# A change to a kernel

A Trainium2 kernel in Tile for eight cores. Each change is traced through the code before it is run; then its result is given, and at the end why.

## The inputs

From the reference program:

~~~python
D_MODEL = 1024
BATCH = 1
SEQ = 512
DEPTH = 1
CHUNK = 64
HEAD_DIM = 64
Q_BLOCK = 128
A_HEADS = 4
A_QK = A_HEADS * 2 * HEAD_DIM
A_WIDTH = A_HEADS * 2 * HEAD_DIM
B_HEADS = 8
B_KV_HEADS = 2
B_WINDOW_CHUNKS = 2
B_WIDTH = B_HEADS * HEAD_DIM
B_KV = B_KV_HEADS * HEAD_DIM
C_HEADS = 8
C_LEFT_CHUNKS = 8
C_WIDTH = C_HEADS * HEAD_DIM
C_MAX_REL = 256
C_REL_SIZE = C_MAX_REL + CHUNK
T5_BUCKETS = 32
T5_MAX_DIST = 128
D_FF = 2816
CONV_W = 3
N_BRANCHES = 3
EPS = 1e-6
NEG_INF = -1e30
IN_SIZES = [A_QK, A_QK, A_WIDTH, B_WIDTH, B_KV, B_KV, C_WIDTH, C_WIDTH, C_WIDTH]
IN_COLS = sum(IN_SIZES)
SPLIT_POINTS = [int(v) for v in np.cumsum(IN_SIZES)[:-1]]
kernel_name = "hybrid_gated_streaming_encoder"
_drawn_inputs = setup_float32
def setup_float32(seed: int = 0) -> dict:
    key = jax.random.key(0)
    ks = jax.random.split(key, 24)
    def nrm(k, shape, scale):
        return jax.random.normal(k, shape, jnp.float32) * scale
    return {
        'x': nrm(ks[0], (BATCH, SEQ, D_MODEL), 1.0),
        'w_in': nrm(ks[1], (DEPTH, D_MODEL, IN_COLS), D_MODEL ** -0.5),
        'lambda_q1': nrm(ks[2], (DEPTH, HEAD_DIM), 0.1),
        'lambda_k1': nrm(ks[3], (DEPTH, HEAD_DIM), 0.1),
        'lambda_q2': nrm(ks[4], (DEPTH, HEAD_DIM), 0.1),
        'lambda_k2': nrm(ks[5], (DEPTH, HEAD_DIM), 0.1),
        'subln_g': 1.0 + nrm(ks[6], (DEPTH, 2 * HEAD_DIM), 0.02),
        't5_table': nrm(ks[7], (T5_BUCKETS, A_HEADS + B_HEADS), 0.5),
        'sinks': nrm(ks[8], (DEPTH, B_HEADS), 0.5),
        'c_rel_table': nrm(ks[9], (DEPTH, C_REL_SIZE, C_HEADS), 0.5),
        'w_proj_a': nrm(ks[10], (DEPTH, A_WIDTH, D_MODEL), A_WIDTH ** -0.5),
        'w_proj_b': nrm(ks[11], (DEPTH, B_WIDTH, D_MODEL), B_WIDTH ** -0.5),
        'w_proj_c': nrm(ks[12], (DEPTH, C_WIDTH, D_MODEL), C_WIDTH ** -0.5),
        'w_gate': nrm(ks[13], (DEPTH, D_MODEL, N_BRANCHES * D_MODEL), D_MODEL ** -0.5),
        'b_gate': nrm(ks[14], (DEPTH, N_BRANCHES * D_MODEL), 0.1),
        'w_out': nrm(ks[15], (DEPTH, D_MODEL, D_MODEL), D_MODEL ** -0.5),
        'g_pre_mix': 1.0 + nrm(ks[16], (DEPTH, D_MODEL), 0.02),
        'g_post_mix': 1.0 + nrm(ks[17], (DEPTH, D_MODEL), 0.02),
        'g_pre_ffn': 1.0 + nrm(ks[18], (DEPTH, D_MODEL), 0.02),
        'g_post_ffn': 1.0 + nrm(ks[19], (DEPTH, D_MODEL), 0.02),
        'w_ffn_up': nrm(ks[20], (DEPTH, D_MODEL, 2 * D_FF), D_MODEL ** -0.5),
        'conv_w': nrm(ks[21], (DEPTH, CONV_W, 2 * D_FF), CONV_W ** -0.5),
        'conv_b': nrm(ks[22], (DEPTH, 2 * D_FF), 0.02),
        'w_ffn_down': nrm(ks[23], (DEPTH, D_FF, D_MODEL), D_FF ** -0.5),
    }
def setup_float32(seed=0):
    import zlib
    import numpy as np
    out = dict(_drawn_inputs(seed))
    spreads = {}
    factors = {'subln_g': 3.289,
     'sinks': 64.0,
     'g_post_mix': 3.477,
     'g_pre_ffn': 3.493,
     'g_post_ffn': 17.39,
     'conv_b': 3.564}
    for name, (base, spread) in spreads.items():
        noise = np.random.default_rng([zlib.crc32(name.encode()), seed]).standard_normal(out[name].shape)
        drawn = base * np.exp(spread * noise) if base else spread * noise
        out[name] = __import__('jax').numpy.asarray(drawn.astype(out[name].dtype))
    for name, factor in factors.items():
        out[name] = (out[name] * factor).astype(out[name].dtype)
    return out
def setup_inputs():
    return {k: jnp.asarray(v).astype(jnp.bfloat16) for k, v in setup_float32(0).items()}
~~~

## The kernel

This version passes the check below.

~~~python
import numpy as np
import ml_dtypes
import concourse.bass as bass
from concourse import mybir
BF = mybir.dt.bfloat16
F32 = mybir.dt.float32
AF = mybir.ActivationFunctionType
OP = mybir.AluOpType
GROUPS = [list(range(8))]
NEG = -1e30
def input_shard_spec():
    return {"w_ffn_down": (None, ("core_a", "core_b", "hbm"), None)}
def _consts():
    ident = np.eye(128, dtype=np.float32)
    anti = ident[::-1].copy()
    p = np.arange(128)
    quarter = (p[:, None] % 32 == p[None, :] % 32).astype(np.float32) / 1024.0
    mats = np.concatenate([ident, anti, quarter], axis=1).astype(ml_dtypes.bfloat16)
    rel = np.arange(640) - 511
    n = np.abs(rel)
    large = 8 + sum((n >= b).astype(np.int64) for b in (12, 16, 23, 32, 46, 64, 91))
    bucket = np.where(rel > 0, 16, 0) + np.where(n < 8, n, large)
    onehot = (np.arange(32)[:, None] == bucket[None, :]).astype(np.float32)
    table = np.zeros((2, 64, 1792), dtype=np.float32)
    table[0, :32, 0:640] = onehot
    table[0, :32, 640:1024] = onehot[:, 256:640]
    table[1, :32, 1408:1792] = onehot[:, 256:640]
    table[1, :, 1024:1088] = np.eye(64)
    table[1, 0, 1088:1343] = 1.0
    table[1, 63, 1343:1408] = 1.0
    onehot = table.reshape(2, 64 * 1792).astype(ml_dtypes.bfloat16)
    sel = np.zeros((8, 4, 128), dtype=np.float32)
    sel[:4, 0, :] = 1.0
    sel[4:, 0, :64] = 1.0
    sel[:4, 1, :] = -1.0
    sel[4:, 1, 64:] = 1.0
    sel[:4, 2, :] = 1.0
    sel[4:, 3, :] = 1.0
    expand = np.zeros((12, 3, 128), dtype=np.float32)
    for g in range(3):
        for q in range(4):
            expand[4 * g + q, g, 32 * q : 32 * q + 32] = 1.0
    return mats, onehot, expand.reshape(12, 384).astype(ml_dtypes.bfloat16), sel.reshape(8, 512).astype(ml_dtypes.bfloat16)
def kernel(tc, ins, outs):
    nc = tc.nc
    mats_np, onehot_np, expand_np, sel_np = _consts()
    expand_d = nc.inline_tensor(expand_np, name="c_expand")
    mats_d = nc.inline_tensor(mats_np, name="c_mats")
    onehot_d = nc.inline_tensor(onehot_np, name="c_onehot")
    sel_d = nc.inline_tensor(sel_np, name="c_sel")
    ps = nc.sync.partition_id()
    pg = nc.gpsimd.partition_id()
    pa = nc.scalar.partition_id()
    w_in, w_gate = ins["w_in"][0], ins["w_gate"][0]
    x, out = ins["x"][0], outs[0][0]
    with (
        tc.sbuf_pool(name="keep", bufs=1) as kp,
        tc.sbuf_pool(name="work", bufs=2) as wp,
        tc.psum_pool(name="banks", bufs=8) as pp,
    ):
        def keep(name, shape, dt=BF, tag=None):
            return kp.tile(shape, dt, name=name, tag=tag or name)
        def bank():
            return pp.tile([128, 512], F32, name="bank", tag="bank")
        def tbank():
            return pp.tile([128, 1024], BF, name="tbank", tag="bank")
        xt = [keep(f"xt{h}", [128, 2, 1024], tag=f"xd{h}") for h in range(2)]
        mats = keep("mats", [128, 384])
        ident, anti, quart_b = mats[:, 0:128], mats[:, 128:256], mats[:, 256:384]
        rows = keep("rows", [4, 128])
        grow1 = keep("grow1", [1, 1024], tag="wg")
        grow_b = keep("grow_b", [128, 1024], tag="wu")
        ones = keep("ones", [1, 128])
        xn = [keep(f"xn{h}", [32, 1024]) for h in range(2)]
        crows = keep("crows", [24, 128])
        warm = keep("warm", [128, 512])
        t5 = keep("t5", [32, 9])
        btab = keep("btab", [64, 1792])
        crel = keep("crel", [64, 5, 2])
        sel = keep("sel", [128, 4, 128])
        lamr = keep("lamr", [128, 4, 64])
        sink_b = keep("sink_b", [128, 1])
        base = ps * 128 + (ps // 4) * 1792
        wq = keep("wq", [128, 8, 128])
        wk = keep("wk", [128, 8, 128])
        wqkb = keep("wqkb", [128, 8, 128])
        wv = keep("wv", [128, 8, 192])
        wg = keep("wg", [128, 8, 3, 128])
        wpa = keep("wpa", [128, 4, 128])
        wpc = keep("wpc", [128, 4, 128])
        wpb = keep("wpb", [64, 8, 128])
        cw = ins["conv_w"][0]
        cb = ins["conv_b"][0:1, :]
        wo = keep("wo", [128, 8, 1024])
        expand = keep("expand", [12, 3, 128])
        grow_in = keep("grow_in", [12, 256])
        xr = [keep(f"xr{h}", [128, 256]) for h in range(2)]
        wu = keep("wu", [128, 8, 704])
        wd = keep("wd", [128, 3, 1024])
        def conv_loads():
            for g in range(2):
                s0 = ps * 352 + 2816 * g
                r0 = 12 * g
                for j in range(3):
                    nc.sync.dma_start(
                        crows[r0 + 2 * j : r0 + 2 * j + 2, :],
                        cw[j, bass.ds(s0, 256)].rearrange("(m c) -> m c", c=128),
                    )
                nc.sync.dma_start(crows[r0 + 6 : r0 + 9, 0:96], cw[:, bass.ds(s0 + 256, 96)])
                nc.sync.dma_start(
                    crows[r0 + 9 : r0 + 11, :], cb[0, bass.ds(s0, 256)].rearrange("(m c) -> m c", c=128)
                )
                nc.sync.dma_start(crows[r0 + 11 : r0 + 12, 0:96], cb[:, bass.ds(s0 + 256, 96)])
        def load_cols(dst, src, start, n):
            nc.sync.dma_start(dst, src[:, bass.ds(start, n)].rearrange("(k p) c -> p k c", p=128))
        def first_loads():
            nc.vector.memset(warm[:], 0.0)
            nc.vector.memset(ones[:], 1.0)
            nc.vector.memset(crows[:], 0.0)
            nc.gpsimd.memset(nhalf[:], -0.5)
            for a in range(2):
                nc.sync.dma_start(xt[0][:, a, :], x[128 * a : 128 * a + 128, :])
            nc.scalar.dma_start(grow1[:], ins["g_pre_mix"][:, :])
            nc.scalar.dma_start(mats[:], mats_d[:, :])
            nc.scalar.dma_start(
                btab[:], onehot_d[bass.ds(pa // 4, 1), :].rearrange("o (p c) -> (o p) c", p=64)
            )
            nc.gpsimd.dma_start(
                crel[:], ins["c_rel_table"][0][:, bass.ds(pg % 4 * 2, 2)].rearrange("(j p) h -> p j h", p=64)
            )
            nc.gpsimd.dma_start(t5[:], ins["t5_table"][:, bass.ds(pg % 4, 9)])
            load_cols(wq[:], w_in, base, 128)
            load_cols(wk[:], w_in, base + 512, 128)
            nc.sync.dma_start(xt[1][:], x[256:512, :].rearrange("(a p) d -> p a d", p=128))
        def qkb_loads():
            load_cols(wqkb[:, :, 0:64], w_in, ps * 64 + 1536, 64)
            load_cols(wqkb[:, :, 64:128], w_in, (ps // 4) * 64 + 2048, 64)
        def sel_loads():
            nc.gpsimd.dma_start(sel[:], sel_d[bass.ds(pg, 1), :].to_broadcast([128, 512]))
            nc.gpsimd.dma_start(sink_b[:], ins["sinks"][0:1, bass.ds(pg, 1)].to_broadcast([128, 1]))
        def lam_loads():
            for j, nm in enumerate(("lambda_q1", "lambda_k1", "lambda_q2", "lambda_k2")):
                nc.gpsimd.dma_start(lamr[:, j, :], ins[nm][0:1, :].to_broadcast([128, 64]))
        def row_loads():
            nc.gpsimd.dma_start(
                rows[0:3, :], ins["b_gate"][0].rearrange("(b c) -> b c", c=1024)[:, bass.ds(pg * 128, 128)]
            )
            nc.gpsimd.dma_start(rows[3:4, :], ins["subln_g"][:, :])
        def second_loads():
            load_cols(wv[:, :, 0:128], w_in, base + 1024, 128)
            load_cols(wv[:, :, 128:192], w_in, (ps // 4) * 64 + 2176, 64)
            for b in range(3):
                load_cols(wg[:, :, b, :], w_gate, ps * 128 + 1024 * b, 128)
            for dst, nm, rowp in ((wpb, "w_proj_b", 64), (wpa, "w_proj_a", 128), (wpc, "w_proj_c", 128)):
                nc.sync.dma_start(
                    dst[:], ins[nm][0][:, bass.ds(ps * 128, 128)].rearrange("(k p) c -> p k c", p=rowp)
                )
            nc.sync.dma_start(expand[:], expand_d[:, :].rearrange("r (g p) -> r g p", g=3))
            for j, nm in enumerate(("g_post_mix", "g_pre_ffn", "g_post_ffn")):
                nc.sync.dma_start(grow_in[4 * j : 4 * j + 4, :], ins[nm][0].rearrange("(q c) -> q c", c=256))
            nc.sync.dma_start(wo[:], ins["w_out"][0].rearrange("(k p) c -> p k c", p=128))
            conv_loads()
            for h in range(2):
                xsrc = x[bass.ds(ps * 16 + 256 * h, 16), :]
                nc.sync.dma_start(
                    xn[h][:],
                    bass.AP(xsrc.tensor, xsrc.offset, [[128 * 1024, 2], [1024, 16], [1, 1024]]),
                )
            for g in range(2):
                load_cols(wu[:, :, 352 * g : 352 * g + 352], ins["w_ffn_up"][0], ps * 352 + 2816 * g, 352)
        def wd_loads():
            nc.gpsimd.dma_start(wd[:, 0:2, :], ins["w_ffn_down"][0][0:256, :].rearrange("(m p) c -> p m c", p=128))
            nc.gpsimd.dma_start(wd[0:96, 2, :], ins["w_ffn_down"][0][256:352, :])
        grow = {nm: keep("row_" + nm, [128, 256]) for nm in ("g_post_mix", "g_pre_ffn", "g_post_ffn")}
        def expand_rows():
            for j, nm in enumerate(("g_post_mix", "g_pre_ffn", "g_post_ffn")):
                pb = bank()
                nc.tensor.matmul(pb[:, 0:256], expand[:, j, :], grow_in[:], start=True, stop=True)
                nc.scalar.activation(grow[nm][:], pb[:, 0:256], AF.Copy, scale=0.5 if j == 0 else 1.0)
        yac = [keep(f"yac{h}", [128, 8, 256]) for h in range(2)]
        ybr = [keep(f"ybr{h}", [64, 8, 256]) for h in range(2)]
        mixr = [keep(f"mixr{h}", [128, 8, 32]) for h in range(2)]
        u2r = [keep(f"u2r{h}", [128, 8, 256]) for h in range(2)]
        dnr = [keep(f"dnr{h}", [128, 8, 256]) for h in range(2)]
        fin = [keep(f"fin{h}", [128, 8, 256]) for h in range(2)]
        shared = [t[:] for pair in (yac, ybr, mixr, u2r, dnr, fin) for t in pair]
        sel_f = keep("sel_f", [128, 2], F32)
        is_a, is_c = sel_f[:, 0:1], sel_f[:, 1:2]
        sink_f = keep("sink_f", [128, 1], F32)
        quart = keep("quart", [128, 128], F32)
        cols = keep("cols", [128, 4], F32)
        ccol = keep("ccol", [128, 24], F32)
        diag = keep("diag", [128, 3, 128])
        nhalf = keep("nhalf", [128, 2], F32)
        hs = [[keep(f"hs{g}{m}", [128, 514]) for m in range(3)] for g in range(2)]
        def late_consts():
            nc.vector.tensor_copy(quart[:], quart_b)
            for g in range(2):
                for m in range(3):
                    nc.gpsimd.memset(hs[g][m][:, 0:2], 0.0)
        def rsqrt(dst, src, eps):
            if eps:
                nc.vector.tensor_scalar(dst, src, eps, None, OP.add)
            nc.gpsimd.tensor_tensor(dst, dst, nhalf[:, 0 : dst.shape[-1]], OP.pow)
        def run(*gens):
            live = list(gens)
            while live:
                for g in list(live):
                    try:
                        next(g)
                    except StopIteration:
                        live.remove(g)
        def warm_up(n):
            pb = bank()
            for _ in range(n):
                nc.tensor.matmul(pb[:, :], warm[:, 0:128], warm[:], start=True, stop=True)
        ut = [keep(f"ut{h}", [128, 8, 256]) for h in range(2)]
        xss = {}
        xgs = {}
        def g_bcast():
            for j in range(2):
                pb = bank()
                nc.tensor.matmul(pb[:], ones[:], grow1[:, 512 * j : 512 * j + 512], start=True, stop=True)
                nc.vector.tensor_copy(grow_b[:, 512 * j : 512 * j + 512], pb[:])
        def x_stats(h):
            ss = wp.tile([128, 2], F32, name="xss")
            for a in range(2):
                ja = wp.tile([128, 1024], BF, name="junka", tag="pt")
                nc.scalar.activation(ja[:], xt[h][:, a, :], AF.Square, scale=1.0 / 32.0, accum_out=ss[:, a : a + 1])
                nc.gpsimd.tensor_scalar(ss[:, a : a + 1], ss[:, a : a + 1], 1e-6, None, OP.add)
                nc.gpsimd.tensor_tensor(ss[:, a : a + 1], ss[:, a : a + 1], nhalf[:, 0:1], OP.pow)
            xss[h] = ss
        def x_g(h):
            xgs[h] = []
            for a in range(2):
                nc.vector.tensor_tensor(xt[h][:, a, :], xt[h][:, a, :], grow_b[:], OP.mult)
        xs_t = {}
        def x_scale(h):
            for a in range(2):
                xs = wp.tile([128, 1024], BF, name="xs")
                nc.vector.tensor_scalar(xs[:], xt[h][:, a, :], xss[h][:, a : a + 1], None, OP.mult)
                xs_t[h, a] = xs
        def prep_x(h):
            for a in range(2):
                xs = xs_t[h, a]
                sl = slice(128 * a, 128 * a + 128)
                for g in range(2):
                    tb = tbank()
                    for k in range(4):
                        nc.tensor.transpose(
                            tb[:, 128 * k : 128 * k + 128], xs[:, 512 * g + 128 * k : 512 * g + 128 * k + 128], ident
                        )
                    dst = ut[h][:, 4 * g : 4 * g + 4, sl]
                    src = tb[:, 0:512].rearrange("p (k t) -> p k t", k=4)
                    (nc.scalar.copy if g == 0 else nc.vector.tensor_copy)(dst, src)
                yield
        m_ac = [keep(f"m_ac{m}", [128, 512], BF) for m in range(2)]
        m_b = keep("m_b", [128, 256], BF)
        gall = keep("gall", [2, 640], tag="wd")
        gall_b = keep("gall_b", [1, 384])
        hank = keep("hank", [128, 1280])
        def bias_a():
            eye = btab[:, 1024:1088]
            mm = nc.tensor.matmul
            lo, hi, hb = bank(), bank(), bank()
            c = lambda j: crel[:, j, :]
            ta = t5[:, 0:1].to_broadcast([32, 2])
            mm(lo[0:2, :], ta, btab[0:32, 0:512], start=True, stop=False)
            mm(lo[0:2, 0:255], c(0), btab[:, 1088:1343], start=False, stop=False)
            for j in range(4):
                mm(lo[0:2, 255 + 64 * j : 319 + 64 * j], c(j), eye, start=False, stop=False)
            mm(lo[0:2, 511:512], c(4), eye[:, 0:1], start=False, stop=True)
            mm(hi[0:2, 0:128], ta, btab[0:32, 512:640], start=True, stop=False)
            mm(hi[0:2, 0:63], c(4), eye[:, 1:64], start=False, stop=False)
            mm(hi[0:2, 63:128], c(4), btab[:, 1343:1408], start=False, stop=True)
            mm(hb[0:1, 0:384], t5[:, 4:5], btab[0:32, 640:1024], start=True, stop=False)
            mm(hb[0:1, 0:384], t5[:, 8:9], btab[0:32, 1408:1792], start=False, stop=True)
            nc.scalar.copy(gall[:, 512:640], hi[0:2, 0:128])
            nc.vector.tensor_copy(gall[:, 0:512], lo[0:2, :])
            nc.scalar.copy(gall_b[:], hb[0:1, 0:384])
        def bias_b():
            for m in range(3):
                n = 512 if m < 2 else 256
                src = gall[m : m + 1, 0:128] if m < 2 else gall_b[:, 0:128]
                src = bass.AP(src.tensor, src.offset, [list(src.ap[0]), [1, 128], [1, n]])
                nc.sync.dma_start(hank[:, 512 * m : 512 * m + n], src)
        def bias_c(m):
            n = 512 if m < 2 else 256
            pb = bank()
            nc.tensor.matmul(pb[:, 0:n], anti, hank[:, 512 * m : 512 * m + n], start=True, stop=True)
            dst = m_ac[m] if m < 2 else m_b
            nc.scalar.copy(dst[:], pb[:, 0:n])
            if m < 2:
                nc.vector.memset(m_ac[m][0:64, 448:512], NEG)
            else:
                nc.vector.memset(m_b[0:64, 0:64], NEG)
                nc.vector.memset(m_b[0:64, 192:256], NEG)
                nc.vector.memset(m_b[64:128, 0:128], NEG)
        qt = keep("qt", [128, 512])
        kt = keep("kt", [128, 512])
        qb = keep("qb", [64, 512])
        kb = keep("kb", [64, 512])
        v0 = keep("v0", [128, 4, 128])
        v1 = keep("v1", [128, 4, 128])
        vb = keep("vb", [128, 4, 64])
        a1 = keep("a1", [128, 128])
        gcol = keep("gcol", [128, 1], F32)
        dots = keep("dots", [128, 2], F32)
        ee = keep("lamexp", [128, 2], F32)
        def sel_prep():
            nc.vector.tensor_copy(sel_f[:, 0:1], sel[:, 2, 0:1])
            nc.vector.tensor_copy(sel_f[:, 1:2], sel[:, 3, 0:1])
            nc.vector.tensor_copy(sink_f[:], sink_b[:])
        def lam_dots():
            junk = keep("lamjunk", [128, 64], F32)
            for j in range(2):
                nc.vector.tensor_tensor_reduce(
                    junk[:], lamr[:, 2 * j, :], lamr[:, 2 * j + 1, :], 1.0, 0.0, OP.mult, OP.add, dots[:, j : j + 1]
                )
            nc.scalar.activation(ee[:], dots[:], AF.Exp)
        def lam_prep():
            lam = keep("lam", [128, 1], F32)
            nc.vector.tensor_tensor(lam[:], ee[:, 0:1], ee[:, 1:2], OP.subtract)
            nc.vector.tensor_scalar(lam[:], lam[:], 0.2, None, OP.add)
            nc.vector.tensor_scalar(lam[:], lam[:], is_a, is_c, OP.mult, OP.add)
            nc.vector.tensor_scalar(a1[:], sel[:, 1, :], lam[:], None, OP.mult)
        def col_prep():
            tp = tbank()
            nc.tensor.transpose(tp[:, 0:4], rows[:], ident[0:4, 0:4])
            nc.vector.tensor_copy(cols[:], tp[:, 0:4])
            nc.vector.tensor_scalar(gcol[:], cols[:, 3:4], 0.8, is_a, OP.mult, OP.mult)
            nc.vector.tensor_scalar(gcol[:], gcol[:], is_c, None, OP.add)
            nc.vector.tensor_scalar(cols[:, 0:3], cols[:, 0:3], 0.5, None, OP.mult)
        def conv_prep():
            tp = tbank()
            nc.tensor.transpose(tp[:, 0:24], crows[:], ident[0:24, 0:24])
            nc.vector.tensor_copy(ccol[:], tp[:, 0:24])
        def diag_prep():
            for j in range(3):
                nc.vector.tensor_scalar(diag[:, j, :], ident, ccol[:, 6 + j : 7 + j], None, OP.mult)
        def in_qk(h):
            sl = slice(256 * h, 256 * h + 256)
            for wt, kind in ((wq, "q"), (wk, "k"), (wqkb, "b")):
                pb = bank()
                for k in range(8):
                    nc.tensor.matmul(pb[:, 0:256], wt[:, k, :], ut[h][:, k, :], start=k == 0, stop=k == 7)
                if kind == "q":
                    nc.scalar.activation(qt[:, sl], pb[:, 0:256], AF.Copy, scale=0.125)
                elif kind == "k":
                    (nc.scalar.copy if h else nc.vector.tensor_copy)(kt[:, sl], pb[:, 0:256])
                else:
                    nc.scalar.activation(qb[:, sl], pb[0:64, 0:256], AF.Copy, scale=0.125)
                    (nc.scalar.copy if h else nc.vector.tensor_copy)(kb[:, sl], pb[64:128, 0:256])
                yield
        def in_v(h):
            for a in range(2):
                t = 2 * h + a
                pb = bank()
                for k in range(8):
                    nc.tensor.matmul(
                        pb[:, 0:192], ut[h][:, k, 128 * a : 128 * a + 128], wv[:, k, :], start=k == 0, stop=k == 7
                    )
                nc.vector.tensor_tensor(v0[:, t, :], pb[:, 0:128], sel[:, 0, :], OP.mult)
                nc.vector.tensor_tensor(v1[:, t, :], pb[:, 0:128], a1[:], OP.mult)
                nc.vector.tensor_copy(vb[:, t, :], pb[:, 128:192])
                yield
        ysa = [keep(f"ysa{h}", [128, 256]) for h in range(2)]
        ysb = [keep(f"ysb{h}", [64, 256]) for h in range(2)]
        att = [{}, {}]
        def spans(t):
            n = 128 * (t + 1)
            nb = 128 if t == 0 else 256
            return [(0, n), (512, n), (1024, nb)], 128 * t + 128 - nb
        def att_start(h):
            st = att[h]
            st["mx"] = wp.tile([128, 6], F32, name="mx")
            st["ng"] = wp.tile([128, 6], F32, name="ng")
            st["sm"] = wp.tile([128, 8], F32, name="sm")
            st["rc"] = wp.tile([128, 6], F32, name="rc")
            st["sp"] = [wp.tile([128, 1280], F32, name="sp") for _ in range(2)]
            st["pr"] = [wp.tile([128, 1280], BF, name="pr") for _ in range(2)]
            st["pt"] = [None, None]
        def score(h, a, m):
            st = att[h]
            t = 2 * h + a
            q0 = 128 * t
            sps, kb0 = spans(t)
            o, w = sps[m]
            sb = bank()
            if m < 2:
                r = slice(64 * m, 64 * m + 64)
                nc.tensor.matmul(sb[:, 0:w], qt[r, q0 : q0 + 128], kt[r, 0:w], start=True, stop=True)
                bias = m_ac[m][:, 512 - w : 512]
                init = -3.0e38
            else:
                nc.tensor.matmul(sb[:, 0:w], qb[:, q0 : q0 + 128], kb[:, kb0 : kb0 + w], start=True, stop=True)
                bias = m_b[:, 256 - w : 256]
                init = sink_f[:]
            c = 3 * a + m
            nc.vector.tensor_tensor_reduce(
                st["sp"][a][:, o : o + w], sb[:, 0:w], bias, 1.0, init, OP.add, OP.max, st["mx"][:, c : c + 1]
            )
            nc.vector.tensor_scalar(st["ng"][:, c : c + 1], st["mx"][:, c : c + 1], -1.0, None, OP.mult)
        def expo(h, a, m):
            st = att[h]
            sm = st["sm"]
            c = 3 * a + m
            o, w = spans(2 * h + a)[0][m]
            nc.scalar.activation(
                st["pr"][a][:, o : o + w],
                st["sp"][a][:, o : o + w],
                AF.Exp,
                bias=st["ng"][:, c : c + 1],
                accum_out=sm[:, c : c + 1],
            )
            if m == 2:
                nc.scalar.activation(sm[:, 6 + a : 7 + a], sink_f[:], AF.Exp, bias=st["ng"][:, c : c + 1])
        def recips(h):
            st = att[h]
            sm = st["sm"]
            for a in range(2):
                nc.vector.tensor_tensor(
                    sm[:, 3 * a + 2 : 3 * a + 3], sm[:, 3 * a + 2 : 3 * a + 3], sm[:, 6 + a : 7 + a], OP.add
                )
            nc.vector.reciprocal(st["rc"][:], sm[:, 0:6])
        def p_trans(h, a, m, eng):
            st = att[h]
            t = 2 * h + a
            if st["pt"][a] is None:
                st["pt"][a] = wp.tile([128, 10, 128], BF, name="pt", tag="pt")
            n = t + 1 if m < 2 else (1 if t == 0 else 2)
            tb = tbank()
            for j in range(n):
                nc.tensor.transpose(
                    tb[:, 128 * j : 128 * j + 128],
                    st["pr"][a][:, 512 * m + 128 * j : 512 * m + 128 * j + 128],
                    ident,
                )
            src = tb[:, 0 : 128 * n].rearrange("p (k t) -> p k t", t=128)
            (nc.scalar.copy if eng else nc.vector.tensor_copy)(st["pt"][a][:, 4 * m : 4 * m + n, :], src)
        def p_v(h):
            st = att[h]
            ys = wp.tile([128, 2, 128], F32, name="ys")
            yn = wp.tile([128, 2, 192], BF, name="yn")
            ss = wp.tile([128, 2], F32, name="yss")
            junk = wp.tile([128, 128], F32, name="yj")
            for a in range(2):
                t = 2 * h + a
                nk = t + 1
                nj = 1 if t == 0 else 2
                kb0 = spans(t)[1] // 128
                pt = st["pt"][a]
                rc = st["rc"]
                ob = bank()
                for m, vt in ((0, v0), (1, v1)):
                    for j in range(nk):
                        nc.tensor.matmul(
                            ob[:, 128 * m : 128 * m + 128],
                            pt[:, 4 * m + j, :],
                            vt[:, j, :],
                            start=j == 0,
                            stop=j == nk - 1,
                        )
                ob2 = bank()
                for j in range(nj):
                    nc.tensor.matmul(
                        ob2[:, 0:64], pt[:, 8 + j, :], vb[:, kb0 + j, :], start=j == 0, stop=j == nj - 1
                    )
                nc.vector.tensor_scalar(ys[:, a, :], ob[:, 0:128], rc[:, 3 * a : 3 * a + 1], None, OP.mult)
                nc.vector.scalar_tensor_tensor(
                    ys[:, a, :], ob[:, 128:256], rc[:, 3 * a + 1 : 3 * a + 2], ys[:, a, :], OP.mult, OP.add
                )
                nc.scalar.activation(yn[:, a, 128:192], ob2[:, 0:64], AF.Copy, scale=rc[:, 3 * a + 2 : 3 * a + 3])
                nc.vector.tensor_tensor_reduce(
                    junk[:], ys[:, a, :], ys[:, a, :], 1.0 / 128.0, 1e-5, OP.mult, OP.add, ss[:, a : a + 1]
                )
                yield
            rsqrt(ss[:], ss[:], None)
            st["yn"] = yn
            yield
            nc.vector.tensor_scalar(ss[:], ss[:], is_a, is_c, OP.mult, OP.add)
            for a in range(2):
                nc.vector.tensor_scalar(yn[:, a, 0:128], ys[:, a, :], ss[:, a : a + 1], None, OP.mult)
            st["yn"] = yn
        def y_out(h):
            yn = att[h]["yn"]
            tb = tbank()
            for a in range(2):
                nc.tensor.transpose(tb[0:64, 128 * a : 128 * a + 128], yn[:, a, 128:192], ident)
            nc.scalar.copy(ysb[h][:], tb[0:64, 0:256])
            tb = tbank()
            for a in range(2):
                nc.tensor.transpose(tb[:, 128 * a : 128 * a + 128], yn[:, a, 0:128], ident)
            nc.vector.tensor_scalar(ysa[h][:], tb[:, 0:256], gcol[:], None, OP.mult)
        th = [keep(f"th{h}", [128, 3, 256], F32, tag=("btab", "hank")[h]) for h in range(2)]
        def gates(h):
            for b in (1, 0, 2):
                pb = bank()
                for k in range(8):
                    nc.tensor.matmul(pb[:, 0:256], wg[:, k, b, :], ut[h][:, k, :], start=k == 0, stop=k == 7)
                nc.scalar.activation(th[h][:, b, :], pb[:, 0:256], AF.Tanh, scale=0.5, bias=cols[:, b : b + 1])
                yield
        mixs = [keep(f"mixs{h}", [128, 256]) for h in range(2)]
        def proj_mix(h):
            parts = {}
            for b, wt, rhs, nk, o in ((1, wpb, ybr, 8, 0), (0, wpa, yac, 4, 0), (2, wpc, yac, 4, 4)):
                pb = bank()
                for k in range(nk):
                    nc.tensor.matmul(pb[:, 0:256], wt[:, k, :], rhs[h][:, o + k, :], start=k == 0, stop=k == nk - 1)
                pm = wp.tile([128, 256], F32, name=f"pm{b}")
                nc.vector.scalar_tensor_tensor(pm[:], th[h][:, b, :], 1.0, pb[:, 0:256], OP.add, OP.mult)
                parts[b] = pm
                if b == 0:
                    nc.gpsimd.tensor_tensor(parts[1][:], parts[0][:], parts[1][:], OP.add)
                yield
            nat = lambda ap: ap.rearrange("p (a s i) -> p a s i", a=2, s=8)
            nc.vector.tensor_tensor(
                mixs[h][:].rearrange("p (s a i) -> p a s i", a=2, s=8), nat(parts[1][:]), nat(parts[2][:]), OP.add
            )
        hres = [keep(f"hres{h}", [128, 256], F32) for h in range(2)]
        xrg = [keep(f"xrg{h}", [128, 256], F32) for h in range(2)]
        u2s = [keep(f"u2s{h}", [128, 256]) for h in range(2)]
        stat = [keep(f"stat{h}", [128, 4], F32) for h in range(2)]
        def res_stats(h):
            pb = bank()
            for q in range(4):
                nc.tensor.matmul(
                    pb[32 * q : 32 * q + 32, 0:256],
                    ident[0:32, 0:32],
                    xn[h][:, 256 * q : 256 * q + 256],
                    start=True,
                    stop=True,
                    tile_position=(0, 32 * q),
                )
            nc.vector.tensor_copy(xr[h][:], pb[:, 0:256])
            junk = wp.tile([128, 256], BF, name="qj")
            nc.scalar.activation(junk[:], xr[h][:], AF.Square, accum_out=stat[h][:, 3:4])
        def res_gain(h):
            nc.gpsimd.tensor_tensor(xrg[h][:], xr[h][:], grow["g_pre_ffn"][:], OP.mult)
        def out_norm(h):
            zb = bank()
            for r in range(8):
                for q in range(4):
                    nc.tensor.matmul(
                        zb[32 * q : 32 * q + 32, 0:256],
                        mixr[h][:, r, :],
                        wo[:, r, 256 * q : 256 * q + 256],
                        start=r == 0,
                        stop=r == 7,
                        tile_position=(0, 32 * q),
                    )
            st = stat[h]
            j0 = wp.tile([128, 256], BF, name="qj")
            zg = wp.tile([128, 256], F32, name="zg")
            nc.vector.tensor_tensor(zg[:], zb[:, 0:256], grow["g_post_mix"][:], OP.mult)
            nc.scalar.activation(j0[:], zb[:, 0:256], AF.Square, scale=0.5, accum_out=st[:, 0:1])
            j1 = wp.tile([128, 256], BF, name="qk")
            nc.scalar.activation(j1[:], zg[:], AF.Square, accum_out=st[:, 1:2])
            j2 = wp.tile([128, 256], BF, name="ql")
            nc.vector.tensor_tensor_reduce(j2[:], zg[:], xr[h][:], 2.0, 0.0, OP.mult, OP.add, st[:, 2:3])
            zgg = wp.tile([128, 256], F32, name="zgg")
            nc.vector.tensor_tensor(zgg[:], zg[:], grow["g_pre_ffn"][:], OP.mult)
            yield
            pb = bank()
            nc.tensor.matmul(pb[:, 0:4], quart[:], st[:], start=True, stop=True)
            sm = wp.tile([128, 4], F32, name="osm")
            nc.vector.tensor_scalar(sm[:], pb[:, 0:4], 1e-6, None, OP.add)
            rs = wp.tile([128, 2], F32, name="ors")
            nc.gpsimd.tensor_tensor(rs[:, 0:1], sm[:, 0:1], nhalf[:, 0:1], OP.pow)
            yield
            t1 = wp.tile([128, 1], F32, name="ot")
            nc.vector.tensor_scalar(t1[:], pb[:, 1:2], rs[:, 0:1], pb[:, 2:3], OP.mult, OP.add)
            nc.vector.tensor_scalar(t1[:], t1[:], rs[:, 0:1], sm[:, 3:4], OP.mult, OP.add)
            nc.gpsimd.tensor_tensor(rs[:, 1:2], t1[:], nhalf[:, 0:1], OP.pow)
            nc.vector.scalar_tensor_tensor(zgg[:], zgg[:], rs[:, 0:1], xrg[h][:], OP.mult, OP.add)
            yield
            u = wp.tile([128, 256], BF, name="u2")
            nc.vector.tensor_scalar(u[:], zgg[:], rs[:, 1:2], None, OP.mult)
            yield
            tb = tbank()
            for j in range(2):
                nc.tensor.transpose(tb[:, 128 * j : 128 * j + 128], u[:, 128 * j : 128 * j + 128], ident)
            nc.vector.tensor_copy(
                u2s[h][:].rearrange("p (q j t) -> p j q t", q=4, j=2),
                tb[:, 0:256].rearrange("p (j q t) -> p j q t", j=2, q=4),
            )
            nc.vector.scalar_tensor_tensor(hres[h][:], zg[:], rs[:, 0:1], xr[h][:], OP.mult, OP.add)
        act = [[keep(f"act{h}{m}", [128, 256]) for m in range(3)] for h in range(2)]
        msz = (128, 128, 96)
        def ffn_mm(h, m, g):
            rhs = u2r[h][:].rearrange("p r (k a i) -> p k a r i", k=8, a=2)
            n = msz[m]
            pb = bank()
            o = 352 * g + 128 * m
            for k in range(8):
                nc.tensor.matmul(
                    pb[0:n, 0:256].rearrange("p (a r i) -> p a r i", a=2, r=8),
                    wu[:, k, o : o + n],
                    rhs[:, k],
                    start=k == 0,
                    stop=k == 7,
                )
            hh = hs[g][m]
            c0 = 256 * h
            nc.scalar.copy(hh[0:n, c0 + 2 : c0 + 258], pb[0:n, 0:256])
            if g == 1 or m < 2:
                tap, bia = taps(m, g)
                acc = wp.tile([128, 256], F32, name=f"cv{g}")
                nc.scalar.activation(acc[0:n, :], pb[0:n, 0:256], AF.Identity, scale=tap[2], bias=bia)
                for j in (1, 0):
                    nc.vector.scalar_tensor_tensor(
                        acc[0:n, :], hh[0:n, c0 + j : c0 + j + 256], tap[j], acc[0:n, :], OP.mult, OP.add
                    )
                accs[h, m, g] = acc
        accs = {}
        def taps(m, g):
            n, r0 = msz[m], 12 * g
            if m < 2:
                tap = [ccol[0:n, r0 + 2 * j + m : r0 + 2 * j + m + 1] for j in range(3)]
                return tap, ccol[0:n, r0 + 9 + m : r0 + 10 + m]
            return [ccol[0:n, r0 + 6 + j : r0 + 7 + j] for j in range(3)], ccol[0:n, r0 + 11 : r0 + 12]
        def ffn_act(h, m):
            n, c0 = msz[m], 256 * h
            ge = wp.tile([128, 256], F32, name="ge")
            if m == 2:
                pb = bank()
                for j in range(3):
                    nc.tensor.matmul(
                        pb[0:n, 0:256],
                        diag[0:n, j, 0:n],
                        hs[0][m][0:n, c0 + j : c0 + j + 256],
                        start=j == 0,
                        stop=j == 2,
                    )
                nc.scalar.activation(ge[0:n, :], pb[0:n, 0:256], AF.Gelu_apprx_tanh, bias=taps(m, 0)[1])
            else:
                nc.scalar.activation(ge[0:n, :], accs[h, m, 0][0:n, :], AF.Gelu_apprx_tanh)
            nc.vector.tensor_tensor(act[h][m][0:n, :], ge[0:n, :], accs[h, m, 1][0:n, :], OP.mult)
        def ffn_up(h):
            ffn_mm(h, 0, 1)
            yield
            ffn_mm(h, 0, 0)
            yield
            ffn_mm(h, 1, 1)
            yield
            ffn_act(h, 0)
            ffn_mm(h, 1, 0)
            yield
            ffn_mm(h, 2, 1)
            yield
            ffn_act(h, 1)
            ffn_mm(h, 2, 0)
            yield
        dns = [None, None]
        def ffn_down(h):
            dns[h] = keep(f"dns{h}", [128, 4, 2, 256], tag=f"xd{h}")
            tiles = [(a, c) for a in range(2) for c in range(2)]
            pbs = {}
            def mm(t, m):
                a, c = t
                if t not in pbs:
                    pbs[t] = bank()
                nc.tensor.matmul(
                    pbs[t][:, :],
                    act[h][m][0 : msz[m], 128 * a : 128 * a + 128],
                    wd[0 : msz[m], m, 512 * c : 512 * c + 512],
                    start=m == 0,
                    stop=m == 2,
                )
            mm(tiles[0], 0)
            mm(tiles[1], 0)
            ffn_act(h, 2)
            mm(tiles[2], 0)
            mm(tiles[3], 0)
            for t in tiles:
                mm(t, 1)
            for t in tiles:
                mm(t, 2)
                a, c = t
                dst = dns[h][:, 2 * c : 2 * c + 2, a, :]
                src = pbs[t][:].rearrange("p (q f) -> p q f", q=2)
                if c == 0:
                    nc.vector.tensor_copy(dst, src)
                else:
                    nc.scalar.copy(dst, src)
                yield
        ofin = [keep(f"ofin{h}", [128, 256]) for h in range(2)]
        def final(h):
            zb = bank()
            for r in range(8):
                nc.tensor.matmul(zb[:, 0:256], ident, dnr[h][:, r, :], start=r == 0, stop=r == 7)
            junk = wp.tile([128, 256], BF, name="qj")
            ss = wp.tile([128, 1], F32, name="fss")
            nc.scalar.activation(junk[:], zb[:, 0:256], AF.Square, accum_out=ss[:])
            zg = wp.tile([128, 256], F32, name="zg")
            nc.vector.tensor_tensor(zg[:], zb[:, 0:256], grow["g_post_ffn"][:], OP.mult)
            pb = bank()
            nc.tensor.matmul(pb[:, 0:1], quart[:], ss[:], start=True, stop=True)
            rs = wp.tile([128, 1], F32, name="frs")
            nc.vector.tensor_scalar(rs[:], pb[:, 0:1], 1e-6, None, OP.add)
            nc.gpsimd.tensor_tensor(rs[:], rs[:], nhalf[:, 0:1], OP.pow)
            nc.vector.scalar_tensor_tensor(ofin[h][:], zg[:], rs[:], hres[h][:], OP.mult, OP.add)
        def store(h, eng):
            for a in range(2):
                r0 = 256 * h + 128 * a
                eng.dma_start(
                    out[r0 : r0 + 128, :].rearrange("p (q c) -> p q c", q=4),
                    fin[h][:].rearrange("p (q a) c -> p q a c", a=2)[:, :, a, :],
                )
        with (
            tc.collective(replica_groups=GROUPS, shared_outs=shared, sems=12) as cc,
            tc.manual_schedule(),
        ):
            sems = list(cc.sems)
            def send(dst, src, **how):
                s = sems.pop(0)
                inc = cc.remote_dma_broadcast_einops(dst, src, remote_sem=s, **how)
                cc.wait_inc(s, inc, acquire=[dst])
            def send_y(h):
                send(ybr[h][:], ysb[h][:], repeat="R p f -> S p R f")
                send(yac[h][:], ysa[h][:], repeat="R p f -> S p R f")
            def send_mix(h):
                send(mixr[h][:], mixs[h][:], rearrange="R p (S f) -> S p R f")
            def send_u2(h):
                send(u2r[h][:], u2s[h][:], repeat="R p f -> S p R f")
            def send_dn(h):
                send(
                    dnr[h][:],
                    dns[h][:].rearrange("p q a c -> p (q a) c"),
                    rearrange="R (S i) b c -> S (b i) R c",
                )
            def send_fin(h):
                send(fin[h][:], ofin[h][:], repeat="R (b i) c -> S (R i) b c", sizes={"b": 8})
            first_loads()
            warm_up(7)
            g_bcast()
            warm_up(6)
            x_stats(0)
            x_g(0)
            x_scale(0)
            sel_loads()
            lam_loads()
            qkb_loads()
            px = prep_x(0)
            next(px)
            next(px)
            bias_a()
            bias_b()
            second_loads()
            qk = in_qk(0)
            x_g(1)
            x_stats(1)
            row_loads()
            next(qk)
            next(qk)
            sel_prep()
            x_scale(1)
            run(qk)
            bias_c(0)
            bias_c(1)
            att_start(0)
            px = prep_x(1)
            score(0, 0, 0)
            score(0, 0, 1)
            expo(0, 0, 0)
            next(px)
            score(0, 1, 0)
            score(0, 1, 1)
            bias_c(2)
            expo(0, 0, 1)
            lam_dots()
            next(px)
            expo(0, 1, 0)
            score(0, 0, 2)
            score(0, 1, 2)
            expo(0, 1, 1)
            lam_prep()
            expo(0, 0, 2)
            expo(0, 1, 2)
            v = in_v(0)
            next(v)
            p_trans(0, 0, 0, 0)
            p_trans(0, 0, 1, 1)
            run(v)
            p_trans(0, 1, 0, 0)
            p_trans(0, 1, 1, 1)
            p_trans(0, 0, 2, 0)
            p_trans(0, 1, 2, 1)
            recips(0)
            qk = in_qk(1)
            next(qk)
            pv = p_v(0)
            next(pv)
            next(pv)
            next(qk)
            next(pv)
            col_prep()
            att_start(1)
            score(1, 0, 0)
            run(pv)
            score(1, 0, 1)
            g0 = gates(0)
            next(g0)
            y_out(0)
            send_y(0)
            score(1, 1, 0)
            late_consts()
            run(qk)
            expo(1, 0, 0)
            expo(1, 0, 1)
            score(1, 1, 1)
            score(1, 0, 2)
            score(1, 1, 2)
            next(g0)
            expo(1, 1, 0)
            expo(1, 1, 1)
            expo(1, 0, 2)
            expo(1, 1, 2)
            run(g0)
            pm0 = proj_mix(0)
            next(pm0)
            for m in range(3):
                p_trans(1, 0, m, m % 2)
            next(pm0)
            run(pm0)
            send_mix(0)
            expand_rows()
            res_stats(0)
            res_stats(1)
            res_gain(0)
            res_gain(1)
            run(in_v(1))
            for m in range(3):
                p_trans(1, 1, m, m % 2)
            recips(1)
            pv = p_v(1)
            next(pv)
            on0 = out_norm(0)
            next(on0)
            next(pv)
            g1 = gates(1)
            next(g1)
            next(on0)
            next(pv)
            next(on0)
            run(pv)
            next(on0)
            run(g1)
            y_out(1)
            send_y(1)
            run(on0)
            send_u2(0)
            conv_prep()
            diag_prep()
            wd_loads()
            pm1 = proj_mix(1)
            run(pm1)
            send_mix(1)
            up0 = ffn_up(0)
            next(up0)
            on1 = out_norm(1)
            next(up0)
            next(on1)
            next(up0)
            next(on1)
            next(up0)
            next(on1)
            next(on1)
            next(up0)
            run(on1)
            send_u2(1)
            run(up0)
            run(ffn_down(0))
            send_dn(0)
            up1 = ffn_up(1)
            for _ in range(4):
                next(up1)
            final(0)
            send_fin(0)
            run(up1)
            run(ffn_down(1))
            send_dn(1)
            store(0, nc.gpsimd)
            warm_up(8)
            final(1)
            send_fin(1)
            store(1, nc.sync)
~~~

## The check

Each version is built for the chip and then run in the instruction-level simulator with its race detector on. The run must end, and the outputs must be finite and agree with the reference within bounds. A version can fail by a data race, a semaphore race, a deadlock, NaN or inf, wrong values, a read of memory that it has not written, or a refusal by the build. The simulator fills memory that was never written with NaN and refuses most reads of bytes that still belong to an earlier tile. Tile gives a tile its slot at its first write; tiles of one tag take their slots in the order in which the code first writes them, while other ready work may be reordered; a deadlock over slots is found when the kernel is built. The race detector takes semaphore waits and drains, with what follows from them, as order. Queue order serves between TensorE's matmuls and transposes, except in the row-tile case below; on another engine it does not order a compute instruction's write after an earlier compute instruction's read, whatever the distance. It also counts as data races, when nothing orders them, two engines on one PSUM bank and 32-partition quadrant, reads included; two matmuls from different row tiles of one tiling mode into one bank and quadrant; and two Pool instructions in which different Q7 cores both read or both write the same 16 partitions, the cores being counted from each operand's start partition. A wait on an engine's compute instruction covers its earlier compute instructions. Most reads of SBUF or PSUM bytes last written under another tensor's name are refused, padding included.

## Change 1, to the kernel above

~~~diff
--- before.py
+++ after.py
@@ -190,7 +190,7 @@
         quart = keep("quart", [128, 128], F32)
         cols = keep("cols", [128, 4], F32)
         ccol = keep("ccol", [128, 24], F32)
-        diag = keep("diag", [128, 3, 128])
+        diag = keep("diag", [128, 2, 3, 128])
         nhalf = keep("nhalf", [128, 2], F32)
         hs = [[keep(f"hs{g}{m}", [128, 514]) for m in range(3)] for g in range(2)]
         def late_consts():
@@ -336,8 +336,10 @@
             nc.tensor.transpose(tp[:, 0:24], crows[:], ident[0:24, 0:24])
             nc.vector.tensor_copy(ccol[:], tp[:, 0:24])
         def diag_prep():
-            for j in range(3):
-                nc.vector.tensor_scalar(diag[:, j, :], ident, ccol[:, 6 + j : 7 + j], None, OP.mult)
+            for m in range(2):
+                for j in range(3):
+                    c = 2 * j + 1 if m == 0 else 6 + j
+                    nc.vector.tensor_scalar(diag[:, m, j, :], ident, ccol[:, c : c + 1], None, OP.mult)
         def in_qk(h):
             sl = slice(256 * h, 256 * h + 256)
             for wt, kind in ((wq, "q"), (wk, "k"), (wqkb, "b")):
@@ -554,7 +556,7 @@
             zg = wp.tile([128, 256], F32, name="zg")
             nc.vector.tensor_tensor(zg[:], zb[:, 0:256], grow["g_post_mix"][:], OP.mult)
             nc.scalar.activation(j0[:], zb[:, 0:256], AF.Square, scale=0.5, accum_out=st[:, 0:1])
-            j1 = wp.tile([128, 256], BF, name="qk")
+            j1 = wp.tile([128, 256], BF, name="qj")
             nc.scalar.activation(j1[:], zg[:], AF.Square, accum_out=st[:, 1:2])
             j2 = wp.tile([128, 256], BF, name="ql")
             nc.vector.tensor_tensor_reduce(j2[:], zg[:], xr[h][:], 2.0, 0.0, OP.mult, OP.add, st[:, 2:3])
@@ -603,15 +605,32 @@
             hh = hs[g][m]
             c0 = 256 * h
             nc.scalar.copy(hh[0:n, c0 + 2 : c0 + 258], pb[0:n, 0:256])
-            if g == 1 or m < 2:
+            if g == 1 or not on_pe(h, m):
                 tap, bia = taps(m, g)
-                acc = wp.tile([128, 256], F32, name=f"cv{g}")
+                acc = wp.tile([128, 256], F32, name=f"cv{g}", bufs=3 if g else 2)
                 nc.scalar.activation(acc[0:n, :], pb[0:n, 0:256], AF.Identity, scale=tap[2], bias=bia)
-                for j in (1, 0):
-                    nc.vector.scalar_tensor_tensor(
-                        acc[0:n, :], hh[0:n, c0 + j : c0 + j + 256], tap[j], acc[0:n, :], OP.mult, OP.add
+                accs[h, m, g] = acc
+        def on_pe(h, m):
+            return m == 2 or (h == 0 and m == 1)
+        def ffn_conv(h, m, g):
+            n, c0 = msz[m], 256 * h
+            if g == 0 and on_pe(h, m):
+                pb = bank()
+                for j in range(3):
+                    nc.tensor.matmul(
+                        pb[0:n, 0:256],
+                        diag[0:n, m - 1, j, 0:n],
+                        hs[0][m][0:n, c0 + j : c0 + j + 256],
+                        start=j == 0,
+                        stop=j == 2,
                     )
-                accs[h, m, g] = acc
+                accs[h, m, 0] = pb
+                return
+            acc, tap = accs[h, m, g], taps(m, g)[0]
+            for j in (1, 0):
+                nc.vector.scalar_tensor_tensor(
+                    acc[0:n, :], hs[g][m][0:n, c0 + j : c0 + j + 256], tap[j], acc[0:n, :], OP.mult, OP.add
+                )
         accs = {}
         def taps(m, g):
             n, r0 = msz[m], 12 * g
@@ -620,37 +639,11 @@
                 return tap, ccol[0:n, r0 + 9 + m : r0 + 10 + m]
             return [ccol[0:n, r0 + 6 + j : r0 + 7 + j] for j in range(3)], ccol[0:n, r0 + 11 : r0 + 12]
         def ffn_act(h, m):
-            n, c0 = msz[m], 256 * h
+            n = msz[m]
             ge = wp.tile([128, 256], F32, name="ge")
-            if m == 2:
-                pb = bank()
-                for j in range(3):
-                    nc.tensor.matmul(
-                        pb[0:n, 0:256],
-                        diag[0:n, j, 0:n],
-                        hs[0][m][0:n, c0 + j : c0 + j + 256],
-                        start=j == 0,
-                        stop=j == 2,
-                    )
-                nc.scalar.activation(ge[0:n, :], pb[0:n, 0:256], AF.Gelu_apprx_tanh, bias=taps(m, 0)[1])
-            else:
-                nc.scalar.activation(ge[0:n, :], accs[h, m, 0][0:n, :], AF.Gelu_apprx_tanh)
+            bias = taps(m, 0)[1] if on_pe(h, m) else 0.0
+            nc.scalar.activation(ge[0:n, :], accs[h, m, 0][0:n, 0:256], AF.Gelu_apprx_tanh, bias=bias)
             nc.vector.tensor_tensor(act[h][m][0:n, :], ge[0:n, :], accs[h, m, 1][0:n, :], OP.mult)
-        def ffn_up(h):
-            ffn_mm(h, 0, 1)
-            yield
-            ffn_mm(h, 0, 0)
-            yield
-            ffn_mm(h, 1, 1)
-            yield
-            ffn_act(h, 0)
-            ffn_mm(h, 1, 0)
-            yield
-            ffn_mm(h, 2, 1)
-            yield
-            ffn_act(h, 1)
-            ffn_mm(h, 2, 0)
-            yield
         dns = [None, None]
         def ffn_down(h):
             dns[h] = keep(f"dns{h}", [128, 4, 2, 256], tag=f"xd{h}")
@@ -669,6 +662,7 @@
                 )
             mm(tiles[0], 0)
             mm(tiles[1], 0)
+            ffn_conv(h, 2, 0)
             ffn_act(h, 2)
             mm(tiles[2], 0)
             mm(tiles[3], 0)
@@ -856,28 +850,43 @@
             pm1 = proj_mix(1)
             run(pm1)
             send_mix(1)
-            up0 = ffn_up(0)
-            next(up0)
             on1 = out_norm(1)
-            next(up0)
+            ffn_mm(0, 0, 1)
+            ffn_mm(0, 0, 0)
             next(on1)
-            next(up0)
+            ffn_mm(0, 1, 1)
             next(on1)
-            next(up0)
+            ffn_conv(0, 0, 1)
             next(on1)
+            ffn_mm(0, 1, 0)
+            ffn_conv(0, 0, 0)
             next(on1)
-            next(up0)
+            ffn_mm(0, 2, 1)
+            ffn_act(0, 0)
             run(on1)
             send_u2(1)
-            run(up0)
+            ffn_conv(0, 1, 1)
+            ffn_conv(0, 1, 0)
+            ffn_act(0, 1)
+            ffn_mm(0, 2, 0)
+            ffn_conv(0, 2, 1)
             run(ffn_down(0))
             send_dn(0)
-            up1 = ffn_up(1)
-            for _ in range(4):
-                next(up1)
+            ffn_mm(1, 0, 1)
+            ffn_conv(1, 0, 1)
+            ffn_mm(1, 0, 0)
+            ffn_conv(1, 0, 0)
+            ffn_mm(1, 1, 1)
+            ffn_conv(1, 1, 1)
+            ffn_act(1, 0)
+            ffn_mm(1, 1, 0)
             final(0)
             send_fin(0)
-            run(up1)
+            ffn_conv(1, 1, 0)
+            ffn_mm(1, 2, 1)
+            ffn_conv(1, 2, 1)
+            ffn_act(1, 1)
+            ffn_mm(1, 2, 0)
             run(ffn_down(1))
             send_dn(1)
             store(0, nc.gpsimd)
~~~

### Trace

1. Hunks in order:
 - `diag` grows from [128,3,128] to [128,2,3,128] bf16, 768 to 1536 B per partition.
 - `diag_prep` runs six DVE `tensor_scalar` calls, with `ccol` columns 1,3,5 and then 6,7,8.
 - `j1` in `out_norm` moves from tag "qk" to "qj", so tag "qk" disappears.
 - `ffn_mm` keeps the copy and the Identity activation. Tag `cv1` gets 3 slots and `cv0` gets 2, and the DVE taps leave.
 - New `on_pe` and `ffn_conv` hold the taps; the PE form uses a fresh bank stored in `accs[h, m, 0]`.
 - `ffn_act` reads `accs` only, and `ffn_up` is deleted.
 - `ffn_down` calls `ffn_conv(h, 2, 0)` before `ffn_act(h, 2)`.
 - The main schedule spells out the calls that `up0` and `up1` made.

2. Space. The Trainium skill's SBUF page gives about 208 KiB usable per partition, and the kernel is large, so the bytes are added with 32-byte padding.
 - Keep pool, from the `xd` tags through `xr`: 69472. Adding `wd` 6144 and the three `grow` rows 1536 gives 77152.
 - `yac`, `ybr`, `mixr`, `u2r`, `dnr`, `fin` add 41984, giving 119136.
 - `sel_f` through `nhalf`, with `diag` at 1536, reach 121408. `hs` is 6 × 1056, giving 127744, and `ut` gives 135936.
 - `m_ac`, `m_b`, `gall_b` and tag "hank" (3072, for `th1`) give 142336.
 - `qt` through `lam` give 149632. `ysa` through `ofin` give 161984.
 - Work pool: `xss`, `pt`, `xs`, the statistics, `sp`, `pr` make 24896. `ys`, `yn`, `yss`, `yj` give 29568, and `pm0` to `pm2` give 35712.
 - `qj` 1024, `ql` 1024, `zg` 2048, `zgg` 2048, three small tags 192 and `u2` 1024 give 43072.
 - `cv1` 3072, `cv0` 2048, `ge` 2048 and the last two small tags 128 give 50368.
 - Total: 161984 + 50368 = 212352, which leaves about 500 B. The old total was 211584: +768 for `diag`, +1024 for `cv1`, −1024 for "qk". It fits, narrowly; any constants the builder places itself would have to fit in what is left.

3. Do the new diagonal columns hold the right taps? `conv_loads` fills `crows[r0 + 2 * j : r0 + 2 * j + 2, :]` with blocks m = 0 and 1 of tap j, so m = 1, g = 0 has tap j in row 2j+1. After the transpose that is `ccol` column 1, 3 or 5, and `c = 2 * j + 1 if m == 0` gives 1, 3, 5. Slot 1 takes 6, 7, 8, the m = 2 rows. `diag[0:n, m - 1, j, 0:n]` maps m = 1 to slot 0 and m = 2 to slot 1. The index agrees with the writer, and `diag_prep()` stands before every FFN call.

4. Is the PE convolution the same function? The removed DVE form adds `tap[j]` times `hh[c0+j : c0+j+256]` for j = 1, 0 and tap 2 times the bank, whose copy sits at c0+2. The PE form sums j = 0, 1, 2 over the same windows. The bias moves to `bias = taps(m, 0)[1] if on_pe(h, m) else 0.0`: for (0,1) it is column 10, and row 9+m = 10 is the m = 1 bias. For (1,1), `on_pe` is false, the Identity activation already added the bias, and 0.0 follows. Tap 2 now sees bf16-rounded h for (0,1), a rounding of the kind m = 2 already has. The weights are bf16 inputs, so the diagonal is exact.

5. Is every `accs` entry made and finished before use?
 - h = 0: mm(0,1), mm(0,0), mm(1,1), conv(0,1), mm(1,0), conv(0,0), mm(2,1), act(0), conv(1,1), conv(1,0), act(1), mm(2,0), conv(2,1), and in `ffn_down` conv(2,0), act(2). Each act follows both of its convs and each conv its mm.
 - h = 1: mm and conv of (0,1), (0,0), (1,1), then act(0), mm(1,0), `final(0)`, conv(1,0), mm(2,1), conv(2,1), act(1), mm(2,0), then conv(2,0) and act(2) in `ffn_down`. Complete.
 - `ffn_mm(0, 1, 0)` creates no `acc`; `accs[h, m, 0] = pb` supplies it before `ffn_act(0, 1)`.

6. Can the `cv1` slots lock? First writes go (0,0), (0,1), (0,2), (1,0), (1,1), (1,2). The first three take slots 0, 1, 2, all live when `ffn_mm(0, 2, 1)` runs before `ffn_act(0, 0)`; two slots would have stuck there, three do not. (1,0) needs `ffn_act(0, 0)`, (1,1) needs `ffn_act(0, 1)`, (1,2) needs `ffn_act(0, 2)`, and all are issued earlier. `cv0` holds only (0,0), (1,0), (1,1) over two slots; (1,1) takes the slot of (0,0), whose reader is long past.

7. PSUM banks. `ffn_down` first writes `tiles[0]`, `tiles[1]`, the conv bank, `tiles[2]`, `tiles[3]`: five banks of eight. The earlier banks have readers already issued. The (0,1) conv bank is read by `ffn_act(0, 1)`, the next call. `on1` holds its statistics bank over `ffn_conv(0, 0, 1)` only, which is DVE work. No cycle; each bank has one writer engine, and Tile orders PE against ACT.

8. `hs` hazards with later taps. For h = 0 the deferred reads cover columns 0 to 257; the h = 1 copy writes 258 to 513. For h = 1, j = 0 and 1 also read 256 and 257, written by the h = 0 copy of the same (g, m). Columns 0:2 come from the Pool memset in `late_consts`. Every byte read is written under `hs`, and tile history supplies the cross-engine waits.

9. "qj" reuse. `j0` and `j1` are discard outputs with ACT as sole accessor, and two slots rotate among `res_stats`, `out_norm` and `final`. Nothing reads them back, so a rotated slot loses nothing, and release depends only on earlier ACT work.

10. Generators and collectives. `out_norm` has four yields; the new schedule has four `next(on1)` and then `run(on1)`, as the old one had. The order `send_u2(1)`, `send_dn(0)`, `send_fin(0)`, `send_dn(1)`, `send_fin(1)` stands, and the `sems` count stays 12. Before `final(0)` the h = 1 matmuls are the same four. No remaining line names `ffn_up`, `up0` or `up1`.

11. Operand legality. Gelu reads fp32 PSUM `[0:n, 0:256]` on ACT with an SBUF bias. The matmul takes bf16 SBUF operands starting at partition 0. The `ffn_conv` DVE inputs start in one quadrant. All are permitted engines and memories.

12. Weighing. No ordering, index or slot fault appeared. The tightest point is SBUF at 212352 B of about 208 KiB. The riskiest new access is the Gelu read of the PE-made `accs[0, 1, 0]`, closed by `accs[h, m, 0] = pb` just before it together with the bias branch. The forecast is a pass, with a space refusal as the residual risk.

Verdict before the run: it passes the check (chance of passing: 88 in 100).

### Result

The version passed the check.

## Why change 1 passed

A near version deadlocked:

~~~text
concourse.bass_interp.DeadlockException: Deadlock detected!
Tile cv1_1106 (needed by I-1107, InstActivation from kernel.py::611) is waiting for a slot of tag 'cv1' (without tag= or offset=, a tile's tag is its name) of pool 'work' (bufs=2); all of that tag's slots are held by cv1_1000, cv1_1067.
If the tiles on a line above must be live at the same time, raise bufs= for their tag or give some of them another tag.
Core 0, ins I-1109, InstActivation from kernel.py::645 deadlocked waiting for instruction I-1107, InstActivation from kernel.py::611 to start in instruction I-1109
[cut]
~~~

From that version to this one:

~~~diff
--- before.py
+++ after.py
@@ -557,5 +557,5 @@
             nc.vector.tensor_tensor(zg[:], zb[:, 0:256], grow["g_post_mix"][:], OP.mult)
             nc.scalar.activation(j0[:], zb[:, 0:256], AF.Square, scale=0.5, accum_out=st[:, 0:1])
-            j1 = wp.tile([128, 256], BF, name="qk")
+            j1 = wp.tile([128, 256], BF, name="qj")
             nc.scalar.activation(j1[:], zg[:], AF.Square, accum_out=st[:, 1:2])
             j2 = wp.tile([128, 256], BF, name="ql")
@@ -608,5 +608,5 @@
             if g == 1 or not on_pe(h, m):
                 tap, bia = taps(m, g)
-                acc = wp.tile([128, 256], F32, name=f"cv{g}")
+                acc = wp.tile([128, 256], F32, name=f"cv{g}", bufs=3 if g else 2)
                 nc.scalar.activation(acc[0:n, :], pb[0:n, 0:256], AF.Identity, scale=tap[2], bias=bia)
                 accs[h, m, g] = acc
~~~

The most breakable place is the order `ffn_mm(0, 2, 1)` then `ffn_act(0, 0)`. The tag "cv1" is first written by the Identity activations of `ffn_mm(0, 0, 1)`, `ffn_mm(0, 1, 1)` and `ffn_mm(0, 2, 1)`. The first of these tiles is released only after `ffn_act(0, 0)`, whose DVE multiply reads `accs[h, m, 1]` and needs that call's Gelu on ACT. So three are live at once, and `bufs=3 if g else 2` gives the third a slot.

The near version had two. Its message says `cv1_1106`, needed by I-1107, waits while `cv1_1000` and `cv1_1067` hold all slots, and I-1109 waits for I-1107. Likely the holders are blocks 0 and 1, I-1107 is block 2's Identity, and I-1109 is the Gelu of `ffn_act(0, 0)` queued behind it on ACT. The rule is the message's: a tile waits until its tag has a slot.

The slot costs 1024 B. Renaming `j1` to "qj" removes tag "qk", two slots of 512 B, and `j1` is a discard output that nothing reads. With 32-byte padding the sum stays 212352 B; keeping "qk" with three slots would give 213376, above the roughly 208 KiB (not run). After block 2, each "cv1" write needs a slot whose `ffn_act` stands earlier.

On a chip. No chip run of this version is shown, and a pass in the simulator leaves that open.

The trace in hindsight. Step 6 decided it: it names the three live "cv1" tiles at `ffn_mm(0, 2, 1)` and says two slots would stick there, which the near version's message shows. Step 2 recounts to 212352 B of about 208 KiB, about 500 B left; the pass settles its doubt about room for builder constants for this build only. Steps 3 to 5 recount too: tap columns 1, 3, 5 and bias column 10 for block 1, and every conv stands before its act.

To carry over. When a schedule moves the last reader of a rotating tile later, list that tag's first writes against the calls that release them and count how many are live at once. If a slot is added near the memory limit, add up the bytes again.
